# A change to a kernel

A Trainium2 kernel in raw Bass. Each change is traced through the code before it is run; then its result is given, and at the end why.

## The inputs

From the reference program:

~~~python
D_MODEL = 1024
BATCH = 1
SEQ = 1024
DEPTH = 2
HEAD_DIM = 128
HEADS_PER_GROUP = 4
ATT_PATTERNS = ((128, 1), (512, 4), (2048, 16))
N_GROUPS = 3
N_ATT_HEADS = N_GROUPS * HEADS_PER_GROUP
ATT_QKV_WIDTH = N_ATT_HEADS * HEAD_DIM
ATT_OUT_WIDTH = HEADS_PER_GROUP * HEAD_DIM
ATT_BLOCK = 64
NEG_INF = -1e30
LRU_WIDTH = D_MODEL
LRU_BLOCKS = 4
LRU_BLOCK_WIDTH = LRU_WIDTH // LRU_BLOCKS
CONV_WIDTH = 4
CONV_LEFT = 2
RG_C = 8.0
NORM_EPS = 1e-6
IN_WIDTH = 3 * ATT_QKV_WIDTH + ATT_OUT_WIDTH + 2 * LRU_WIDTH + 2 * D_MODEL
kernel_name = "hybrid_dilated_attn_rglru_encoder"
_drawn_inputs = setup_inputs
def setup_inputs(seed: int = 0) -> dict:
    key = jax.random.key(seed)
    ks = jax.random.split(key, 16)
    f32 = jnp.float32
    nrm = lambda k, shp, scale: jax.random.normal(k, shp, f32) * scale
    a_init = jax.random.uniform(ks[11], (DEPTH, 2, LRU_WIDTH), f32, 0.9, 0.999)
    p0 = a_init ** (1.0 / RG_C)
    return {
        "x": nrm(ks[0], (BATCH, SEQ, D_MODEL), 1.0),
        "norm_g": 1.0 + nrm(ks[1], (DEPTH, D_MODEL), 0.1),
        "w_in": nrm(ks[2], (DEPTH, D_MODEL, IN_WIDTH), D_MODEL ** -0.5),
        "b_gate": nrm(ks[3], (DEPTH, 2 * D_MODEL), 0.1),
        "conv_w": nrm(ks[4], (DEPTH, CONV_WIDTH, LRU_WIDTH), CONV_WIDTH ** -0.5),
        "conv_b": nrm(ks[5], (DEPTH, LRU_WIDTH), 0.05),
        "rg_w_a": nrm(ks[6], (DEPTH, 2, LRU_BLOCKS, LRU_BLOCK_WIDTH, LRU_BLOCK_WIDTH), LRU_BLOCK_WIDTH ** -0.5),
        "rg_b_a": nrm(ks[7], (DEPTH, 2, LRU_WIDTH), 0.1),
        "rg_w_x": nrm(ks[8], (DEPTH, 2, LRU_BLOCKS, LRU_BLOCK_WIDTH, LRU_BLOCK_WIDTH), LRU_BLOCK_WIDTH ** -0.5),
        "rg_b_x": nrm(ks[9], (DEPTH, 2, LRU_WIDTH), 0.1),
        "rg_lam": jnp.log(p0) - jnp.log1p(-p0),
        "w_o_att": nrm(ks[12], (DEPTH, ATT_OUT_WIDTH, D_MODEL), ATT_OUT_WIDTH ** -0.5),
        "w_o_lru": nrm(ks[13], (DEPTH, LRU_WIDTH, D_MODEL), LRU_WIDTH ** -0.5),
        "w_out": nrm(ks[14], (DEPTH, D_MODEL, D_MODEL), D_MODEL ** -0.5),
        "final_g": 1.0 + nrm(ks[15], (D_MODEL,), 0.1),
    }
def setup_inputs(seed=0):
    import zlib
    import numpy as np
    out = dict(_drawn_inputs(seed))
    spreads = {}
    factors = {'rg_b_a': 5.793, 'rg_b_x': 3.164}
    for name, (base, spread) in spreads.items():
        noise = np.random.default_rng([zlib.crc32(name.encode()), seed]).standard_normal(out[name].shape)
        drawn = base * np.exp(spread * noise) if base else spread * noise
        out[name] = __import__('jax').numpy.asarray(drawn.astype(out[name].dtype))
    for name, factor in factors.items():
        out[name] = (out[name] * factor).astype(out[name].dtype)
    return out
~~~

## The kernel

This version passes the check below. Parts that the changes do not touch are left out, as marked.

~~~python
from contextlib import ExitStack
import numpy as np
import concourse.bass as bass
from concourse import mybir
ALU = mybir.AluOpType
ACT = mybir.ActivationFunctionType
F32 = mybir.dt.float32
F32R = mybir.dt.float32r
P = 128
D_MODEL, SEQ, DEPTH = 1024, 1024, 2
KT = D_MODEL // P
HALF = 512
HEADS_PER_GROUP, N_GROUPS, HEAD_DIM = 4, 3, 128
# ... lines 14 to 16 left out
DILATION = (1, 4, 16)
WINDOW_HALF = 64
BLOCKS, BLOCK_W, CONV_W = 4, 256, 4
TPB = BLOCK_W // P
# ... lines 21 to 27 stand in the diff
def phases(**n):
    return {name: n.get(name, 0) for name, _ in PHASES}
JOBS = phases(PRE=2, LRU=6, LRUL=8, LMIX=4, LMIXL=4, QK=2, ATT=10, ATTL=10, AMIX=4, AMIXL=2, WOUT=2, WOUTL=2)
N_JOBS = sum(JOBS[name] * times for name, times in PHASES)
class Count:
    def __init__(self, sem, per, head=0, by=1):
        self.sem, self.per, self.head, self.by = sem, per, head, by
# ... lines 35 to 39 left out
    def after(self, l, phase, i, k):
        return (l * self.layer + i * self.per[phase] + (self.start[phase] + k)) * self.by + self.head
# ... lines 42 to 59 left out
N_STATS = 24
SCORES_AT, VT_AT, PT_AT = [0, 6, 11], [4, 9, 13], 15
# ... lines 62 to 67 stand in the diff
    x = lambda b: [("w_in", x_at + (TPB * b + t) * P) for t in range(TPB)]
    gate = lambda which, m: ("w_in", gate_at + which * D_MODEL + m * P)
# ... lines 70 to 79 left out
        jobs += [qkv(0, 0, h + 1), qkv(1, 0, h + 1)] if h + 1 < HEADS_PER_GROUP else [gate(0, 0), gate(0, 1)]
    for i in range(KT // 2):
# ... lines 82 to 88 stand in the diff
            names[0] += 1
            return ctx.enter_context(nc.semaphore(name))
        def count(name, head=0, by=1, **per):
            return Count(sem(name), phases(**per), head, by)
        def counts(name, head=0, by=1, **per):
            return Count(sem(name), per, head, by)
        half_jobs = {name: n // 2 for name, n in JOBS.items()}
        dense = dict(JOBS, LRU=4, LRUL=6)
        raw_in = [counts(f"raw_in{p}", by=16, **half_jobs) for p in range(2)]
        w_hi = counts("w_hi", **JOBS)
        w_lo = counts("w_lo", head=2, **JOBS)
# ... lines 100 to 117 stand in the diff
        xl_dve = count("xl_dve", PRE=KT // 2)
        xl_pool = count("xl_pool", PRE=KT // 2)
        fin_ready = sem("fin_ready")
        x_kept = count("x_kept", by=16, PRE=KT)
# ... lines 122 to 128 stand in the diff
        decay_ready = count("decay_ready", LRU=4, LRUL=4)
        half_decay = count("half_decay", LRU=4, LRUL=4)
# ... lines 131 to 150 left out
        asm_start = count("asm_start", ATT=1, ATTL=1)
        ya_hi = count("ya_hi", ATT=1, ATTL=1)
# ... lines 153 to 159 stand in the diff
        out_done = sem("out_done")
        KB = 1024
        base = (nc.sbuf_base + 63) // 64 * 64
        at = [base]
        def place(name, shape, dtype=F32, offset=None):
            size = int(np.prod(shape[1:])) * 4
            if offset is None:
                offset = at[0]
                at[0] += (size + 31) // 32 * 32
            assert offset + size <= nc.sbuf_usable_end, (name, offset + size)
            return nc.alloc_sbuf_tensor_at(name, shape, dtype, offset=offset)
# ... lines 171 to 174 left out
        wh = place("wh", [P, 2, KT * P], F32R)
        wl = place("wl", [P, 2, KT * P], F32R)
        xh = place("xh", [P, KT, SEQ], F32R)
        xl = place("xl", [P, KT, SEQ], F32R)
        m_at = region(32)
        stream = place("stream", [P, KT, SEQ], offset=m_at)
# ... lines 181 to 184 left out
        y_at = region(64)
        yh = place("yh", [P, KT, SEQ], F32R, offset=y_at)
        yl = place("yl", [P, KT, SEQ], F32R, offset=y_at + 32 * KB)
        yah = place("yah", [P, ATT_KT, SEQ], F32R, offset=y_at)
# ... lines 189 to 194 stand in the diff
        root1 = place("root1", [P, 2, SEQ], offset=t_at + 16 * KB)
        gated1 = place("gated1", [P, 2, SEQ], offset=t_at + 24 * KB)
# ... lines 197 to 199 left out
        vT = place("vT", [P, SEQ], offset=t_at + 8 * KB)
        pT = place("pT", [P, 3, HALF], offset=t_at + 12 * KB)
# ... lines 202 to 213 stand in the diff
        par_all = place("par_all", [P, DEPTH, N_PAR])
        par = place("par", [P, N_PAR])
# ... lines 216 to 222 stand in the diff
        rowmax = place("rowmax", [P, N_STATS])
# ... lines 224 to 227 left out
        pair = [ctx.enter_context(nc.psum_tensor(f"pair{n}", [P, SEQ], F32)) for n in range(4)]
# ... lines 229 to 234 left out
        def hold(engine, semaphore, value):
            if not isinstance(value, int):
                value = engine.to_reg(value)
            engine.wait_ge(started, 1)
            engine.wait_ge(semaphore, value)
        def one(i):
            return slice(i, i + 1) if isinstance(i, int) else bass.ds(i, 1)
        def col(table, i):
            return table[:, one(i)]
        def tile_of(tensor, i):
            return tensor[:, i, :] if isinstance(i, int) else tensor[:, bass.ds(i, 1), :].rearrange("p a s -> p (a s)")
# ... lines 246 to 267 left out
            return ap.rearrange("p (j b n) -> p j b n", b=2, j=8)
# ... lines 269 to 279 stand in the diff
                j = l * N_JOBS + i * JOBS[phase] + (start + k)
                hold(sp, w_lo.sem, w_lo.after(l, phase, i, k - 1))
                src = blocks[j] if isinstance(j, int) else blocks[bass.ds(j, 1)].rearrange("a p c -> (a p) c")
                sp.dma_start(raw[:, k % 2, 0:width], src[:, 0:width]).then_inc(raw_in[k % 2].sem, 16)
            def keep_stream(l):
                hold(sp, sumsq_step.sem, sumsq_step.after(l, "PRE", 0, 0))
                for n in range(KT):
                    sp.dma_start(kept[n], stream[:, n, :]).then_inc(x_kept.sem, 16)
            def load_old(l, phase, i):
                for p in range(2):
                    if phase == "WOUT":
                        hold(sp, pair_free[p].sem, pair_free[p].after(l, phase, i, 0))
# ... lines 292 to 372 left out
            for n in range(KT):
                sp.wait_ge(fin_ready, n + 1)
                sp.dma_start(outT[n], stream[:, n, :]).then_inc(out_done, 16)
            sp.wait_ge(out_done, 16 * KT)
        @block.scalar
        def _(act):
            def split_hi(l, phase, i, k, width=KT * P):
                r = raw_in[k % 2]
                act.wait_ge(r.sem, r.after(l, phase, i, k // 2 + 1))
# ... lines 382 to 402 stand in the diff
            def rec_tanh(l, phase, i, b, o):
# ... lines 404 to 408 left out
                act.activation(to[:, t, :], pair[q][:], ACT.Tanh, scale=0.5, bias=col(half, bias_at))\
                    .then_inc(pair_free[q].sem, 1)
            def rec_decay(l, phase, i, b, d):
                root = (root0, root1)[d]
                for t in range(2):
                    q = (2 + d * 4 + t * 2) % 4
                    act.wait_ge(pair_free[q].sem, pair_free[q].after(l, phase, i, RG_FREES[d * 4 + t * 2]))
# ... lines 416 to 432 left out
            def merge_gate(l, branch, m, p):
                act.activation(tile_of(stream, m) if branch else gate[:, p, :], pair[p][:], ACT.Tanh, scale=0.5,
                               bias=col(half, m + (HALF_GATT, HALF_GLRU)[branch])).then_inc(pair_free[p].sem, 1)
# ... lines 436 to 524 left out
            def attention(l, phase, h, last):
# ... lines 526 to 547 left out
                else:
# ... lines 549 to 551 left out
                    split_next(l, phase, h, 1)
# ... lines 553 to 581 stand in the diff
                lru(l, "LRUL", 0, 3, True)
# ... lines 583 to 601 left out
                split_merged(l, 7)
                with act.Fori(0, 3) as i:
# ... lines 604 to 613 stand in the diff
            pool.memset(ones[:], 1.0).then_inc(w_lo.sem, 1)
            pool.memset(negmax[:], 0.0).then_inc(started, 1)
            def low(to, full, high, signal):
                pool.tensor_tensor(to, full, high.bitcast(F32), ALU.subtract).then_inc(signal.sem, 1)
            def split_lo(l, phase, i, k, width=KT * P):
                pool.wait_ge(w_hi.sem, w_hi.after(l, phase, i, k + 1))
                low(wl[:, k % 2, 0:width], raw[:, k % 2, 0:width], wh[:, k % 2, 0:width], w_lo)
# ... lines 621 to 629 left out
            def lru(l, phase, i, b, last):
                for k in range(2, 6):
                    split_lo(l, phase, i, k)
                if last:
                    for k in (6, 7):
                        split_lo(l, phase, i, k)
                    split_lo(l, "LMIX", 0, 0)
                else:
                    for t in range(2):
                        split_next(l, phase, i, t)
                        low_xc(l, phase, i, b + 1, t)
                for t in range(2):
# ... lines 642 to 665 stand in the diff
                lru(l, "LRUL", 0, 3, True)
# ... lines 667 to 685 left out
                with pool.Fori(0, 3) as i:
                    for k in (2, 3):
# ... lines 688 to 697 stand in the diff
                        add_square(p, sq_ready.after(l, "WOUT", i, p + 1), sumsq_step.after(l, "WOUT", i, p))
# ... lines 699 to 701 left out
        def _(dve):
            for n, s in enumerate([pair_free[0], pair_free[1], pair_free[2], pair_free[3], bank_free[0], bank_free[1],
# ... lines 704 to 711 stand in the diff
                                  rinv[:].unsqueeze(2).broadcast_to([P, KT, P]), ALU.mult).then_inc(norm_step.sem, 1)
# ... lines 713 to 735 stand in the diff
                    instruction.then_inc(par_step.sem, 1)
                    n[0] += 1
                    dve.wait_ge(par_step.sem, par_step.after(l, "PRE", 0, n[0]))
                lam = par[:, PAR_LAM:PAR_LAM + 2 * KT]
                step(dve.tensor_scalar(half[:], par[:, PAR_GATE:PAR_GATE + N_HALF], 0.5, None, ALU.mult))
                step(dve.scalar_tensor_tensor(out=lam_t[:, 0, :], in0=lam, scalar=-1.0, in1=lam, op0=ALU.mult,
                                              op1=ALU.max))
                step(dve.tensor_scalar(lam_t[:, 5, :], lam, -1.0, 0.0, ALU.mult, ALU.max))
                dve.wait_ge(lam_exp.sem, lam_exp.after(l, "PRE", 0, 1))
                step(dve.tensor_scalar(lam_t[:, 2, :], lam_t[:, 1, :], 2.0, None, ALU.add))
                step(dve.reciprocal(lam_t[:, 3, :], lam_t[:, 2, :]))
                step(dve.tensor_tensor(lam_t[:, 2, :], lam_t[:, 3, :], lam_t[:, 1, :], ALU.mult))
                step(dve.tensor_tensor(lam_t[:, 3, :], lam_t[:, 2, :], lam_t[:, 2, :], ALU.mult))
                step(dve.tensor_scalar(lam_t[:, 4, :], lam_t[:, 3, :], 1.0 / 17, None, ALU.mult))
                for odd in range(15, 1, -2):
                    step(dve.scalar_tensor_tensor(out=lam_t[:, 4, :], in0=lam_t[:, 4, :], scalar=1.0 / odd,
                                                  in1=lam_t[:, 3, :], op0=ALU.add, op1=ALU.mult))
                step(dve.scalar_tensor_tensor(out=lam_t[:, 4, :], in0=lam_t[:, 4, :], scalar=1.0, in1=lam_t[:, 2, :],
                                              op0=ALU.add, op1=ALU.mult))
                step(dve.scalar_tensor_tensor(out=lam_t[:, 3, :], in0=lam_t[:, 4, :], scalar=2.0, in1=lam_t[:, 5, :],
                                              op0=ALU.mult, op1=ALU.add))
                step(dve.tensor_scalar(decay_k[:], lam_t[:, 3, :], -4.0, None, ALU.mult))
                step(dve.tensor_scalar(half_k[:], lam_t[:, 3, :], 2.0, None, ALU.mult))
                assert n[0] == 20
# ... lines 760 to 774 stand in the diff
                for t in range(2):
                    dve.wait_ge(silu_tanh.sem, silu_tanh.after(l, phase, i, t + 1))
                    dve.scalar_tensor_tensor(out=silu[:, t, :], in0=silu[:, t, :], scalar=1.0, in1=pair[t][:],
                                             op0=ALU.add, op1=ALU.mult).then_inc(pair_free[t].sem, 1)
                for d in range(2):
                    for t in range(2):
                        o = d * 4 + t * 2 + 1
                        q = (2 + o) % 4
                        dve.wait_ge(pair_free[q].sem, pair_free[q].after(l, phase, i, RG_FREES[o]))
                        gated = (gated0, gated1)[d]
                        dve.scalar_tensor_tensor(out=gated[:, t, :], in0=gated[:, t, :], scalar=1.0, in1=xc[:, t, :],
                                                 op0=ALU.add, op1=ALU.mult).then_inc(rec_step.sem, 1)
# ... lines 787 to 853 left out
            def attention(l, phase, h, last):
# ... lines 855 to 879 left out
                token = by_group(2, acc[:])
                dve.tensor_tensor(token, token, in_group(2, pair[3][:]), ALU.add).then_inc(pair_free[3].sem, 1)
                if last:
                    combine(den_in, den_step, l, phase, h, ALU.add)
                dve.wait_ge(pair_free[3].sem, pair_free[3].after(l, phase, h, 2))
                dve.tensor_tensor(acc[:], acc[:], silu_a[:], ALU.mult).then_inc(asm_step.sem, 1)
                dve.wait_ge(asm_step.sem, asm_step.after(l, phase, h, 2))
                dve.wait_ge(rden_in.sem, rden_in.after(l, phase, h, 1))
                dve.tensor_tensor(acc[:], acc[:], rden[:], ALU.mult).then_inc(asm_step.sem, 1)
                dve.wait_ge(ya_hi.sem, ya_hi.after(l, phase, h, 1))
                slot = HEADS_PER_GROUP - 1 if last else h
# ... lines 891 to 910 stand in the diff
                    lru(l, "LRU", b, b, False)
                lru(l, "LRUL", 0, 3, True)
# ... lines 913 to 919 left out
                attention(l, "ATTL", 0, True)
                with dve.Fori(0, 3) as i:
# ... lines 922 to 932 stand in the diff
                for p in range(2):
                    add_residual(l, "WOUTL", 0, p, KT - 2 + p)
            normalise(DEPTH, final=True)
        @block.tensor
        def _(pe):
            def product(out, k, high, low, ks, begin=True, end=True, ready=None):
                for n in ks:
                    if ready:
                        ready(n)
                    columns = slice(n * P, (n + 1) * P)
                    for w, x, first, final in ((wh, high, True, False), (wh, low, False, False), (wl, high, False, True)):
                        for s in range(2):
                            token = slice(s * HALF, (s + 1) * HALF)
                            e = pe.matmul(out[:, token], w[:, k % 2, columns], x[:, n, token],
                                          start=begin and first and n == ks[0],
                                          stop=end and final and n == ks[-1])
                return e
            def dense(l, phase, i, k, use, high=xh, low=xl, tiles=KT, done=None, ready=None):
                pe.wait_ge(w_lo.sem, w_lo.after(l, phase, i, k + 1))
# ... lines 952 to 967 stand in the diff
                pe.wait_ge(w_lo.sem, w_lo.after(l, phase, i, k + 1))
                for t in range(2):
                    for which in range(2):
# ... lines 971 to 973 left out
                        for n in range(TPB):
                            at_w = which * 2 * BLOCK_W + n * BLOCK_W + t * P
                            for w, x, first, final in ((wh, yh, True, False), (wh, yl, False, False),
                                                       (wl, yh, False, True)):
                                for s in range(2):
                                    token = slice(s * HALF, (s + 1) * HALF)
                                    if isinstance(b, int):
                                        moving = x[:, b * TPB + n, token]
                                    else:
                                        moving = x[:, bass.ds(b * TPB + n, 1), token].rearrange("p a s -> p (a s)")
# ... lines 984 to 1000 stand in the diff
                    dense(l, phase, i, k, k // 2 + 1)
# ... lines 1002 to 1004 left out
            def score(l, phase, h, g):
                for n, u in enumerate(UNITS_OF[g]):
                    use = SCORES_AT[g] + n
                    bank_use(l, phase, h, use)
                    for _, kind, idx, column, width, stat in UNITS[u]:
# ... lines 1010 to 1017 left out
                        else:
                            first, end = idx * length, (idx + 1) * length
# ... lines 1020 to 1075 left out
            def attention(l, phase, h, last):
# ... lines 1077 to 1100 left out
                if last:
                    output(l, phase, h, last)
                    dense(l, phase, h, 9, 5)
# ... lines 1104 to 1118 stand in the diff
                    for k in range(2):
# ... lines 1120 to 1126 left out
                hold(pe, pair_free[2].sem, pair_free[2].after(l, "QK", 0, 0))
# ... lines 1128 to 1130 left out
                hold(pe, ya_lo.sem, ya_lo.after(l, "AMIX", 0, 0))
                with pe.Fori(0, 3) as i:
                    for k in range(2):
                        dense(l, "AMIX", i, k, 0, yah, yal, ATT_KT)
                    for k in range(2, 4):
# ... lines 1136 to 1149 stand in the diff
        start[name] = total
# ... lines 1151 to 1158 left out
def _columns(v):
    return v.reshape(-1, KT, P).transpose(2, 0, 1).reshape(P, -1)
def _bias_tables():
# ... lines 1162 to 1168 left out
    for (g, kind), at in BIAS_AT.items():
        delta = np.abs({"mid": mid, "edge": edge, "full": full}[kind])
        for h in range(HEADS_PER_GROUP):
            bias = -slopes[g * HEADS_PER_GROUP + h] * (delta * DILATION[g]).astype(np.float32)
            table[h, :, at:at + delta.shape[1]] = np.where(delta <= WINDOW_HALF, bias, np.float32(MASKED))
    return table
def kernel(x, norm_g, w_in, b_gate, conv_w, conv_b, rg_w_a, rg_b_a, rg_w_x, rg_b_x, rg_lam, w_o_att, w_o_lru, w_out,
# ... lines 1176 to 1181 left out
    blocks = np.zeros((DEPTH * N_JOBS, P, KT * P), np.float32)
    for l in range(DEPTH):
        for j, what in enumerate(job_columns()):
# ... lines 1185 to 1188 left out
            else:
# ... lines 1190 to 1202 stand in the diff
    nc = bacc.Bacc("TRN2", target_bir_lowering=False, num_devices=1, dynamic_dma_scratch_size=1024)
    args = [nc.dram_tensor(name, a.shape, mybir.dt.from_np(a.dtype), kind="ExternalInput").ap()
            for name, a in arrays.items()]
    out = nc.dram_tensor("outT", (KT, P, SEQ), F32, kind="ExternalOutput").ap()
# ... lines 1207 to 1209 left out
~~~

## The check

Each version is built for the chip and then run in the instruction-level simulator with its race detector on. The run must end, and the outputs must be finite and agree with the reference within bounds. A version can fail by a data race, a semaphore race, a deadlock, NaN or inf, wrong values, a read of memory that it has not written, or a refusal by the build. The simulator fills memory that was never written with NaN and refuses most reads of bytes that still belong to an earlier tile.

## Change 1, to the kernel above

~~~diff
--- before.py
+++ after.py
@@ -21,7 +21,7 @@
 EPS = 1e-6
 SCALE = float(HEAD_DIM) ** -0.5
 MASKED = -1e30
-PAR_NORM, PAR_CONV, PAR_CONV_B, PAR_GATE, PAR_RGA, PAR_RGX, PAR_LAM, N_PAR = 0, 8, 40, 48, 64, 80, 96, 112
+PAR_CONV, PAR_CONV_B, PAR_GATE, PAR_RGA, PAR_RGX, PAR_LAM, N_PAR = 0, 32, 40, 56, 72, 88, 104
 HALF_GATT, HALF_GLRU, HALF_RGA, HALF_RGX, N_HALF = 0, 8, 16, 32, 48
 PHASES = (("PRE", 1), ("LRU", 3), ("LRUL", 1), ("LMIX", 2), ("LMIXL", 1), ("QK", 1), ("ATT", 3), ("ATTL", 1),
           ("AMIX", 3), ("AMIXL", 1), ("WOUT", 3), ("WOUTL", 1))
@@ -62,6 +62,9 @@
 BANK_USES = PT_AT + N_UNITS
 BIAS_AT = {(0, "mid"): 0, (0, "edge"): 256, (1, "mid"): 384, (1, "edge"): 640, (2, "full"): 768}
 N_BIAS = 896
+ML_POOL = (3, 6)
+ML_DVE = tuple(m for m in range(KT) if m not in ML_POOL)
+SPREAD_AT = 3
 def job_columns():
     x_at, glru_at = 3 * QKV + ATT_OUT, 3 * QKV + ATT_OUT + D_MODEL
     gate_at = glru_at + D_MODEL
@@ -82,7 +85,7 @@
         jobs += [("w_o_att", (2 * i + t) * P) for t in range(2)]
         jobs += [gate(0, 2 * i + 2), gate(0, 2 * i + 3)] if 2 * i + 2 < KT else []
     return jobs + [("w_out", m * P) for m in range(KT)]
-def build(nc, xT, blocks, params, final_g, bias_table, identity, outT):
+def build(nc, xT, blocks, params, norm_table, bias_table, identity, outT):
     with ExitStack() as ctx:
         names = [0]
         def sem(name):
@@ -100,18 +103,21 @@
         job_done = counts("job_done", **dense)
         rg_done = count("rg_done", LRU=8, LRUL=8)
         norm_done = count("norm_done", PRE=2)
+        x_used = count("x_used", PRE=KT - 1)
         pair_free = [
-            count("pair_free0", head=1, PRE=2, LRU=4, LRUL=5, LMIX=2, LMIXL=2, QK=1, ATT=5, ATTL=5, AMIX=2, AMIXL=1,
+            count("pair_free0", head=1, PRE=1, LRU=4, LRUL=5, LMIX=2, LMIXL=2, QK=1, ATT=5, ATTL=5, AMIX=2, AMIXL=1,
                   WOUT=1, WOUTL=1),
             count("pair_free1", head=1, PRE=1, LRU=4, LRUL=5, LMIX=2, LMIXL=2, QK=1, ATT=6, ATTL=6, AMIX=2, AMIXL=1,
                   WOUT=1, WOUTL=1),
-            count("pair_free2", head=1, LRU=2, LRUL=2),
-            count("pair_free3", head=1, LRU=2, LRUL=2, ATT=2, ATTL=2),
+            count("pair_free2", head=1, PRE=1, LRU=2, LRUL=2),
+            count("pair_free3", head=1, PRE=1, LRU=2, LRUL=2, ATT=2, ATTL=2),
         ]
         bank_free = [count(f"bank_free{n}", head=1, ATT=BANK_USES // 2, ATTL=BANK_USES // 2) for n in range(2)]
         x_in = [sem(f"x_in{n}") for n in range(KT)]
         sq_ready = count("sq_ready", head=KT, WOUT=2, WOUTL=2)
         sumsq_step = count("sumsq_step", head=KT + 1, WOUT=2, WOUTL=2, AMIXL=1)
+        xg_hi = count("xg_hi", head=KT, WOUT=2, WOUTL=2)
+        xg_lo = count("xg_lo", head=KT, WOUT=2, WOUTL=2)
         norm_step = count("norm_step", PRE=2)
         xf_ready = count("xf_ready", PRE=KT)
         xh_ready = count("xh_ready", PRE=KT)
@@ -122,7 +128,8 @@
         par_step = count("par_step", PRE=20)
         lam_exp = count("lam_exp", PRE=1)
         conv_init = count("conv_init", PRE=2, LRU=2)
-        conv_step = count("conv_step", PRE=4, LRU=4)
+        x_scaled = count("x_scaled", PRE=1)
+        conv_step = count("conv_step", PRE=6, LRU=4)
         xc_hi = count("xc_hi", PRE=2, LRU=2)
         xc_lo = count("xc_lo", PRE=2, LRU=2)
         silu_tanh = count("silu_tanh", LRU=2, LRUL=2, ATT=1, ATTL=1)
@@ -153,7 +160,8 @@
         ya_lo = count("ya_lo", ATT=1, ATTL=1)
         mix_done = count("mix_done", AMIX=2, AMIXL=2)
         mh_ready = count("mh_ready", AMIXL=KT)
-        ml_ready = count("ml_ready", AMIXL=KT)
+        ml_dve = count("ml_dve", AMIXL=len(ML_DVE))
+        ml_pool = count("ml_pool", AMIXL=len(ML_POOL))
         xold_in = [count(f"xold_in{p}", by=16, WOUT=1, WOUTL=1) for p in range(2)]
         const_in = sem("const_in")
         started = sem("started")
@@ -189,6 +197,11 @@
         yal = place("yal", [P, ATT_KT, SEQ], F32R, offset=y_at + 16 * KB)
         scores = place("scores", [P, N_UNITS, HALF], offset=y_at + 32 * KB)
         values = place("values", [P, N_GROUPS, KT, P], offset=y_at + 32 * KB + N_UNITS * 2 * KB)
+        mh = place("mh", [P, KT, SEQ], F32R, offset=y_at + 32 * KB)
+        ml = place("ml", [P, KT, SEQ], F32R, offset=y_at)
+        xf = place("xf", [P, 4, SEQ], offset=y_at + 16 * KB)
+        xs = place("xs", [P, 2, SEQ], offset=y_at + 48 * KB)
+        lam_t = place("lam_t", [P, 6, 2 * KT], offset=y_at + 60 * KB)
         t_at = region(32)
         xc = place("xc", [P, 2, SEQ], offset=t_at)
         silu = place("silu", [P, 2, SEQ], offset=t_at + 8 * KB)
@@ -202,12 +215,10 @@
         acc = place("acc", [P, SEQ], offset=t_at + 20 * KB)
         rden = place("rden", [P, SEQ], offset=t_at + 24 * KB)
         silu_a = place("silu_a", [P, SEQ], offset=t_at + 28 * KB)
-        xf = place("xf", [P, 2, SEQ], offset=t_at)
         xold = place("xold", [P, 2, SEQ], offset=t_at + 8 * KB)
         sq = place("sq", [P, 2, SEQ], offset=t_at + 16 * KB)
         sumsq = place("sumsq", [P, SEQ], offset=t_at + 24 * KB)
         diag = place("diag", [P, KT, P], offset=t_at + 28 * KB)
-        lam_t = place("lam_t", [P, 6, 2 * KT], offset=t_at + 8 * KB)
         bias = place("bias", [P, N_BIAS])
         ident = place("ident", [P, P])
         ones = place("ones", [P, P])
@@ -216,7 +227,7 @@
         half = place("half", [P, N_HALF])
         decay_k = place("decay_k", [P, 2 * KT])
         half_k = place("half_k", [P, 2 * KT])
-        gfin = place("gfin", [P, KT])
+        norm_g = place("norm_g", [P, (DEPTH + 1) * KT])
         eps = place("eps", [P, 1])
         rms = place("rms", [P, KT])
         rinv = place("rinv", [P, KT])
@@ -269,11 +280,9 @@
         block = ctx.enter_context(nc.Block())
         @block.sync
         def _(sp):
-            for n in range(KT):
-                sp.dma_start(stream[:, n, :], xT[n]).then_inc(x_in[n], 16)
             sp.dma_start(ident[:], identity).then_inc(const_in, 16)
             sp.dma_start(par_all[:], params).then_inc(const_in, 16)
-            sp.dma_start(gfin[:], final_g).then_inc(const_in, 16)
+            sp.dma_start(norm_g[:], norm_table).then_inc(const_in, 16)
             sp.dma_start(bias[:], bias_table[0]).then_inc(bias_in.sem, 16)
             def load(l, phase, i, k, width=KT * P):
                 start = JOBS_START[phase]
@@ -382,21 +391,29 @@
                 act.activation(wh[:, k % 2, 0:width], raw[:, k % 2, 0:width], ACT.Copy).then_inc(w_hi.sem, 1)
             def job(l, phase, i, k):
                 act.wait_ge(job_done.sem, job_done.after(l, phase, i, k))
-            def normalise(l, final=False):
+            def root_mean_square(l):
                 act.wait_ge(norm_done.sem, norm_done.after(l, "PRE", 0, 1))
-                act.activation(rms[:], pair[0][:, 0:KT], ACT.Sqrt, bias=eps[:], scale=1.0 / D_MODEL)\
-                    .then_inc(pair_free[0].sem, 1)
-                if final:
-                    return
-                for k in range(KT):
-                    act.wait_ge(xf_ready.sem, xf_ready.after(l, "PRE", 0, k + 1))
-                    act.activation(xh[:, k, :], xf[:, k % 2, :], ACT.Copy).then_inc(xh_ready.sem, 1)
+                act.activation(rms[:], pair[2][:, 0:KT], ACT.Sqrt, bias=eps[:], scale=1.0 / D_MODEL)\
+                    .then_inc(pair_free[2].sem, 1)
+            def take_x(l, t):
+                job(l, "PRE", 0, t + 1)
+                act.activation(xs[:, t, :], pair[t][:], ACT.Copy).then_inc(pair_free[t].sem, 1)
+            def xn_hi(l, k):
+                if k < KT - 1:
+                    act.wait_ge(x_used.sem, x_used.after(l, "PRE", 0, k + 1))
+                else:
+                    job(l, "PRE", 0, 2)
+                act.wait_ge(xf_ready.sem, xf_ready.after(l, "PRE", 0, k + 1))
+                act.activation(xh[:, k, :], xf[:, k % 4, :], ACT.Copy).then_inc(xh_ready.sem, 1)
             def start_conv(l, phase, i, b, t):
                 c = b * TPB + t
-                act.activation(xc[:, t, :], pair[t][:], ACT.Identity, scale=col(par, c + (PAR_CONV + 2 * KT)),
+                act.activation(xc[:, t, :], xs[:, t, :] if phase == "PRE" else pair[t][:], ACT.Identity, scale=col(par, c + (PAR_CONV + 2 * KT)),
                                bias=col(par, c + PAR_CONV_B)).then_inc(conv_init.sem, 1)
             def split_xc(l, phase, i, b, t, frees):
-                act.wait_ge(pair_free[t].sem, pair_free[t].after(l, phase, i, frees))
+                if phase == "PRE":
+                    act.wait_ge(conv_step.sem, conv_step.after(l, phase, i, 3 * t + 3))
+                else:
+                    act.wait_ge(pair_free[t].sem, pair_free[t].after(l, phase, i, frees))
                 act.activation(tile_of(yh, b * TPB + t), xc[:, t, :], ACT.Copy).then_inc(xc_hi.sem, 1)
             def square(tile, p, step, n):
                 act.activation(sq[:, p, :], tile, ACT.Square).then_inc(sq_ready.sem, 1)
@@ -553,29 +570,44 @@
                     assemble(l, phase, h)
             def split_merged(l, m):
                 act.wait_ge(mix_done.sem, mix_done.after(l, "AMIX", 0, m + 1))
-                act.activation(xh[:, m, :], stream[:, m, :], ACT.Copy, scale=0.5).then_inc(mh_ready.sem, 1)
-            def square_new(l, phase, i, p, n):
+                act.activation(mh[:, m, :], stream[:, m, :], ACT.Copy).then_inc(mh_ready.sem, 1)
+            def gain_hi(tile, n, gain):
+                act.activation(tile_of(xh, n), tile, ACT.Copy, scale=col(norm_g, gain)).then_inc(xg_hi.sem, 1)
+            def take_new(l, phase, i, p, n):
                 act.wait_ge(pair_free[p].sem, pair_free[p].after(l, phase, i, 1))
+                gain_hi(tile_of(stream, n), n, l * KT + (KT + n))
                 act.wait_ge(sumsq_step.sem, sumsq_step.after(l, phase, i, p - 1))
                 square(tile_of(stream, n), p, sq_ready, n)
             for n in range(KT):
+                act.dma_start(stream[:, n, :], xT[n]).then_inc(x_in[n], 16)
+            act.wait_ge(const_in, 48)
+            for n in range(KT):
                 act.wait_ge(x_in[n], 16)
+                gain_hi(stream[:, n, :], n, n)
                 if n >= 2:
                     act.wait_ge(sumsq_step.sem, n)
                 square(stream[:, n, :], n % 2, sq_ready, n)
-            act.wait_ge(const_in, 48)
             with act.Fori(0, DEPTH) as l:
                 split_hi(l, "PRE", 0, 0)
                 split_hi(l, "PRE", 0, 1)
-                normalise(l)
                 act.wait_ge(par_step.sem, par_step.after(l, "PRE", 0, 3))
                 act.activation(lam_t[:, 1, :], lam_t[:, 0, :], ACT.Exp, scale=-1.0).then_inc(lam_exp.sem, 1)
+                take_x(l, 0)
+                split_hi(l, "LRU", 0, 0)
+                root_mean_square(l)
                 act.wait_ge(par_step.sem, par_step.after(l, "PRE", 0, 20))
+                for k in range(KT):
+                    xn_hi(l, k)
+                    if k == 1:
+                        act.wait_ge(x_scaled.sem, x_scaled.after(l, "PRE", 0, 1))
+                        start_conv(l, "PRE", 0, 0, 0)
+                    if k == 3:
+                        take_x(l, 1)
+                        split_hi(l, "LRU", 0, 1)
+                act.wait_ge(pair_free[3].sem, pair_free[3].after(l, "PRE", 0, 1))
+                start_conv(l, "PRE", 0, 0, 1)
                 for t in range(2):
-                    job(l, "PRE", 0, t + 1)
-                    start_conv(l, "PRE", 0, 0, t)
-                    split_hi(l, "LRU", 0, t)
-                    split_xc(l, "PRE", 0, 0, t, (2, 1)[t])
+                    split_xc(l, "PRE", 0, 0, t, 0)
                 act.wait_ge(x_kept.sem, x_kept.after(l, "PRE", 0, KT))
                 with act.Fori(0, 3) as b:
                     lru(l, "LRU", b, b, False)
@@ -604,10 +636,10 @@
                     for p in range(2):
                         job(l, "WOUT", i, p + 1)
                         split_next(l, "WOUT", i, p)
-                        square_new(l, "WOUT", i, p, i * 2 + p)
+                        take_new(l, "WOUT", i, p, i * 2 + p)
                 for p in range(2):
-                    square_new(l, "WOUTL", 0, p, KT - 2 + p)
-            normalise(DEPTH, final=True)
+                    take_new(l, "WOUTL", 0, p, KT - 2 + p)
+            root_mean_square(DEPTH)
         @block.gpsimd
         def _(pool):
             pool.memset(eps[:], EPS).then_inc(w_lo.sem, 1)
@@ -642,24 +674,23 @@
                     low_y(l, phase, i, b, t)
                 if last:
                     split_lo(l, "LMIX", 0, 1)
-            def clear_sum(value):
+            def clear_sum():
                 pool.memset(sumsq[:], 0.0).then_inc(sumsq_step.sem, 1)
-                pool.wait_ge(sumsq_step.sem, value)
             def add_square(p, have, prior):
                 pool.wait_ge(sq_ready.sem, have)
                 pool.wait_ge(sumsq_step.sem, prior)
                 pool.tensor_tensor(sumsq[:], sumsq[:], sq[:, p, :], ALU.add).then_inc(sumsq_step.sem, 1)
-            clear_sum(1)
-            for n in range(KT):
-                add_square(n % 2, n + 1, n + 1)
+            clear_sum()
             with pool.Fori(0, DEPTH) as l:
                 split_lo(l, "PRE", 0, 0)
                 split_lo(l, "PRE", 0, 1)
+                split_lo(l, "LRU", 0, 0)
                 for k in range(1, KT, 2):
                     pool.wait_ge(xh_ready.sem, xh_ready.after(l, "PRE", 0, k + 1))
-                    low(xl[:, k, :], xf[:, 1, :], xh[:, k, :], xl_pool)
+                    low(xl[:, k, :], xf[:, k % 4, :], xh[:, k, :], xl_pool)
+                    if k == 3:
+                        split_lo(l, "LRU", 0, 1)
                 for t in range(2):
-                    split_lo(l, "LRU", 0, t)
                     low_xc(l, "PRE", 0, 0, t)
                 with pool.Fori(0, 3) as b:
                     lru(l, "LRU", b, b, False)
@@ -688,10 +719,14 @@
                         split_lo(l, "AMIX", i, k)
                     for k in (0, 1):
                         split_next(l, "AMIX", i, k, ATT_OUT)
-                hold(pool, mix_done.sem, mix_done.after(l, "AMIXL", 0, 1))
-                clear_sum(sumsq_step.after(l, "AMIXL", 0, 1))
-                for k in (0, 1):
-                    split_lo(l, "WOUT", 0, k)
+                split_lo(l, "WOUT", 0, 0)
+                hold(pool, job_done.sem, job_done.after(l, "AMIXL", 0, 2))
+                for n, m in enumerate(ML_POOL):
+                    pool.wait_ge(mh_ready.sem, mh_ready.after(l, "AMIXL", 0, m + 1))
+                    low(ml[:, m, :], stream[:, m, :], mh[:, m, :], ml_pool)
+                    if n == 0:
+                        split_lo(l, "WOUT", 0, 1)
+                clear_sum()
                 with pool.Fori(0, 3) as i:
                     for p in range(2):
                         split_next(l, "WOUT", i, p)
@@ -704,8 +739,12 @@
                                    y_lo, asm_step]):
                 dve.memset(rowmax[:, n:n + 1], 0.0).then_inc(s.sem, 1)
             dve.wait_ge(const_in, 48)
+            def gain_lo(tile, n, gain):
+                dve.scalar_tensor_tensor(out=tile_of(xl, n), in0=tile, scalar=col(norm_g, gain),
+                                         in1=tile_of(xh, n).bitcast(F32), op0=ALU.mult, op1=ALU.subtract)\
+                    .then_inc(xg_lo.sem, 1)
             def normalise(l, final=False):
-                dve.wait_ge(pair_free[0].sem, pair_free[0].after(l, "PRE", 0, 1))
+                dve.wait_ge(pair_free[2].sem, pair_free[2].after(l, "PRE", 0, 1))
                 dve.reciprocal(rinv[:], rms[:]).then_inc(norm_step.sem, 1)
                 dve.wait_ge(norm_step.sem, norm_step.after(l, "PRE", 0, 1))
                 dve.tensor_tensor(diag[:], ident[:].unsqueeze(1).broadcast_to([P, KT, P]),
@@ -713,23 +752,25 @@
                 dve.wait_ge(norm_done.sem, norm_done.after(l, "PRE", 0, 2))
                 if final:
                     for k in range(KT):
-                        dve.scalar_tensor_tensor(out=stream[:, k, :], in0=stream[:, k, :], scalar=gfin[:, k:k + 1],
-                                                 in1=pair[1][:], op0=ALU.mult, op1=ALU.mult).then_inc(fin_ready, 1)
+                        dve.scalar_tensor_tensor(out=stream[:, k, :], in0=stream[:, k, :],
+                                                 scalar=col(norm_g, DEPTH * KT + k), in1=pair[3][:],
+                                                 op0=ALU.mult, op1=ALU.mult).then_inc(fin_ready, 1)
                     return
-                dve.wait_ge(par_step.sem, par_step.after(l, "PRE", 0, 1))
-                for k in range(KT + 1):
-                    if k < KT:
-                        if k == 3 or k == 5 or k == 7:
-                            dve.wait_ge(xl_pool.sem, xl_pool.after(l, "PRE", 0, k // 2))
-                        elif k % 2 == 0 and k:
-                            dve.wait_ge(xl_dve.sem, xl_dve.after(l, "PRE", 0, k // 2))
-                        dve.scalar_tensor_tensor(out=xf[:, k % 2, :], in0=stream[:, k, :],
-                                                 scalar=par[:, PAR_NORM + k:PAR_NORM + k + 1], in1=pair[1][:],
-                                                 op0=ALU.mult, op1=ALU.mult).then_inc(xf_ready.sem, 1)
-                    if k % 2 == 1:
+                dve.wait_ge(pair_free[0].sem, pair_free[0].after(l, "PRE", 0, 1))
+                dve.tensor_tensor(xs[:, 0, :], xs[:, 0, :], pair[3][:], ALU.mult).then_inc(x_scaled.sem, 1)
+                for k in range(KT):
+                    if k >= 4 and k % 2:
+                        dve.wait_ge(xl_pool.sem, xl_pool.after(l, "PRE", 0, k // 2 - 1))
+                    elif k >= 4:
+                        dve.wait_ge(xl_dve.sem, xl_dve.after(l, "PRE", 0, k // 2 - 1))
+                    dve.scalar_tensor_tensor(out=xf[:, k % 4, :], in0=stream[:, k, :], scalar=col(norm_g, l * KT + k),
+                                             in1=pair[3][:], op0=ALU.mult, op1=ALU.mult).then_inc(xf_ready.sem, 1)
+                    if k % 2:
                         dve.wait_ge(xh_ready.sem, xh_ready.after(l, "PRE", 0, k))
-                        dve.tensor_tensor(xl[:, k - 1, :], xf[:, 0, :], xh[:, k - 1, :].bitcast(F32), ALU.subtract)\
-                            .then_inc(xl_dve.sem, 1)
+                        dve.tensor_tensor(xl[:, k - 1, :], xf[:, (k - 1) % 4, :], xh[:, k - 1, :].bitcast(F32),
+                                          ALU.subtract).then_inc(xl_dve.sem, 1)
+                dve.wait_ge(pair_free[1].sem, pair_free[1].after(l, "PRE", 0, 1))
+                dve.tensor_tensor(xs[:, 1, :], xs[:, 1, :], pair[3][:], ALU.mult).then_inc(pair_free[3].sem, 1)
             def prepare(l):
                 n = [1]
                 def step(instruction):
@@ -760,15 +801,17 @@
             def conv(l, phase, i, b, t):
                 c = b * TPB + t
                 dve.wait_ge(conv_init.sem, conv_init.after(l, phase, i, t + 1))
+                taken = phase == "PRE"
+                x = xs[:, t, :] if taken else pair[t][:]
                 for n, tap in enumerate((0, 1, 3)):
                     shift = tap - 2
                     lo, hi = max(0, -shift), SEQ - max(0, shift)
                     if n:
-                        dve.wait_ge(conv_step.sem, conv_step.after(l, phase, i, 2 * t + n))
-                    dve.scalar_tensor_tensor(out=xc[:, t, lo:hi], in0=pair[t][:, lo + shift:hi + shift],
+                        dve.wait_ge(conv_step.sem, conv_step.after(l, phase, i, (3 if taken else 2) * t + n))
+                    dve.scalar_tensor_tensor(out=xc[:, t, lo:hi], in0=x[:, lo + shift:hi + shift],
                                              scalar=col(par, c + (PAR_CONV + tap * KT)), in1=xc[:, t, lo:hi],
                                              op0=ALU.mult, op1=ALU.add)\
-                        .then_inc((conv_step, conv_step, pair_free[t])[n].sem, 1)
+                        .then_inc((conv_step, conv_step, conv_step if taken else pair_free[t])[n].sem, 1)
             def lru(l, phase, i, b, last):
                 def after(k):
                     dve.wait_ge(rec_step.sem, rec_step.after(l, phase, i, k))
@@ -891,20 +934,27 @@
                 dve.scalar_tensor_tensor(out=tile_of(yal, slot), in0=acc[:], scalar=0.5,
                                          in1=tile_of(yah, slot).bitcast(F32), op0=ALU.mult, op1=ALU.subtract)\
                     .then_inc(ya_lo.sem, 1)
-            def split_merged(l, m):
+            def merged_lo(l, m):
                 dve.wait_ge(mh_ready.sem, mh_ready.after(l, "AMIXL", 0, m + 1))
-                dve.scalar_tensor_tensor(out=xl[:, m, :], in0=stream[:, m, :], scalar=0.5,
-                                         in1=xh[:, m, :].bitcast(F32), op0=ALU.mult, op1=ALU.subtract)\
-                    .then_inc(ml_ready.sem, 1)
+                dve.tensor_tensor(ml[:, m, :], stream[:, m, :], mh[:, m, :].bitcast(F32), ALU.subtract)\
+                    .then_inc(ml_dve.sem, 1)
             def add_residual(l, phase, i, p, n):
                 dve.wait_ge(job_done.sem, job_done.after(l, phase, i, p + 1))
                 dve.wait_ge(xold_in[p].sem, xold_in[p].after(l, phase, i, 1))
-                dve.tensor_tensor(tile_of(stream, n), xold[:, p, :], pair[p][:], ALU.add)\
-                    .then_inc(pair_free[p].sem, 1)
+                dve.scalar_tensor_tensor(out=tile_of(stream, n), in0=pair[p][:], scalar=0.5, in1=xold[:, p, :],
+                                         op0=ALU.mult, op1=ALU.add).then_inc(pair_free[p].sem, 1)
+                dve.wait_ge(xg_hi.sem, xg_hi.after(l, phase, i, p + 1))
+                gain_lo(tile_of(stream, n), n, l * KT + (KT + n))
+            for n in range(KT):
+                dve.wait_ge(xg_hi.sem, n + 1)
+                gain_lo(stream[:, n, :], n, n)
+                dve.wait_ge(sq_ready.sem, n + 1)
+                dve.wait_ge(sumsq_step.sem, n + 1)
+                dve.tensor_tensor(sumsq[:], sumsq[:], sq[:, n % 2, :], ALU.add).then_inc(sumsq_step.sem, 1)
             with dve.Fori(0, DEPTH) as l:
                 dve.tensor_copy(par[:], tile_of(par_all, l)).then_inc(par_step.sem, 1)
+                prepare(l)
                 normalise(l)
-                prepare(l)
                 for t in range(2):
                     conv(l, "PRE", 0, 0, t)
                 with dve.Fori(0, 3) as b:
@@ -922,11 +972,9 @@
                     for p in range(2):
                         mix_att(l, "AMIX", i, p, i * 2 + p)
                 for p in range(2):
-                    for m in range(3 * p, 3 * p + 3):
-                        split_merged(l, m)
                     mix_att(l, "AMIXL", 0, p, KT - 2 + p)
-                split_merged(l, 6)
-                split_merged(l, 7)
+                for m in ML_DVE:
+                    merged_lo(l, m)
                 with dve.Fori(0, 3) as i:
                     for p in range(2):
                         add_residual(l, "WOUT", i, p, i * 2 + p)
@@ -952,16 +1000,19 @@
                 q = pair_free[k % 2]
                 pe.wait_ge(q.sem, q.after(l, phase, i, use))
                 product(pair[k % 2], k, high, low, range(tiles), ready=ready).then_inc(job_done.sem, 1)
-            def normalise(l):
+            def sum_squares(l):
                 pe.wait_ge(sumsq_step.sem, sumsq_step.after(l, "PRE", 0, 0))
-                pe.wait_ge(pair_free[0].sem, pair_free[0].after(l, "PRE", 0, 0))
+                for n in range(2):
+                    pe.wait_ge(bank_free[n].sem, bank_free[n].after(l, "PRE", 0, 0))
+                pe.wait_ge(pair_free[2].sem, pair_free[2].after(l, "PRE", 0, 0))
                 for n in range(KT):
-                    e = pe.matmul(pair[0][:, n:n + 1], sumsq[:, n * P:(n + 1) * P], ones[:, 0:1], start=True, stop=True)
+                    e = pe.matmul(pair[2][:, n:n + 1], sumsq[:, n * P:(n + 1) * P], ones[:, 0:1], start=True, stop=True)
                 e.then_inc(norm_done.sem, 1)
+            def spread_inverse(l):
                 pe.wait_ge(norm_step.sem, norm_step.after(l, "PRE", 0, 2))
-                pe.wait_ge(pair_free[1].sem, pair_free[1].after(l, "PRE", 0, 0))
+                pe.wait_ge(pair_free[3].sem, pair_free[3].after(l, "PRE", 0, 0))
                 for n in range(KT):
-                    e = pe.matmul(pair[1][:, n * P:(n + 1) * P], ones[:], diag[:, n, :], start=True, stop=True)
+                    e = pe.matmul(pair[3][:, n * P:(n + 1) * P], ones[:], diag[:, n, :], start=True, stop=True)
                 e.then_inc(norm_done.sem, 1)
             def rg(l, phase, i, b, d):
                 k = 2 + d
@@ -984,17 +1035,13 @@
                                     e = pe.matmul(pair[(2 + o) % 4][:, token], w[:, k % 2, at_w:at_w + P], moving,
                                                   start=first and n == 0, stop=final and n == TPB - 1)
                         e.then_inc(rg_done.sem, 1)
-            def lru(l, phase, i, b, last):
+            def lru(l, phase, i, b, last, ready=None):
                 for k in range(2):
-                    dense(l, phase, i, k, 0)
+                    dense(l, phase, i, k, 0, ready=ready if k == 0 else None)
                 if last:
                     pe.wait_ge(xc_lo.sem, xc_lo.after(l, "LRUL", 0, 0))
                 else:
                     pe.wait_ge(xc_lo.sem, xc_lo.after(l, phase, i, 0))
-                if last or isinstance(b, int):
-                    pass
-                for n in range(2):
-                    pe.wait_ge(bank_free[n].sem, bank_free[n].after(l, "PRE", 0, 0))
                 rg(l, phase, i, b, 0)
                 rg(l, phase, i, b, 1)
                 for k in range(4, JOBS[phase]):
@@ -1104,15 +1151,38 @@
                 else:
                     dense(l, phase, h, 9, 4)
                     output(l, phase, h, last)
+            def out_job(l, i):
+                pe.wait_ge(w_lo.sem, w_lo.after(l, "WOUT", i, 1))
+                pe.wait_ge(pair_free[0].sem, pair_free[0].after(l, "WOUT", i, 0))
+                for w, x in ((wh, mh), (wl, mh), (wh, ml)):
+                    for n in range(KT):
+                        if x is ml:
+                            ready, at = (ml_pool, ML_POOL) if n in ML_POOL else (ml_dve, ML_DVE)
+                            pe.wait_ge(ready.sem, ready.after(l, "AMIXL", 0, at.index(n) + 1))
+                        elif w is wh:
+                            pe.wait_ge(mh_ready.sem, mh_ready.after(l, "AMIXL", 0, n + 1))
+                        for s in range(2):
+                            token = slice(s * HALF, (s + 1) * HALF)
+                            e = pe.matmul(pair[0][:, token], w[:, 0, n * P:(n + 1) * P], x[:, n, token],
+                                          start=w is wh and x is mh and n == 0, stop=x is ml and n == KT - 1)
+                e.then_inc(job_done.sem, 1)
             with pe.Fori(0, DEPTH) as l:
-                normalise(l)
+                def xg_ready(n):
+                    pe.wait_ge(xg_lo.sem, xg_lo.after(l, "PRE", 0, n + 1 - KT))
                 def xn_ready(n):
                     s = (xl_dve, xl_pool)[n % 2]
                     pe.wait_ge(s.sem, s.after(l, "PRE", 0, n // 2 + 1))
-                dense(l, "PRE", 0, 0, 1, ready=xn_ready)
-                dense(l, "PRE", 0, 1, 0)
+                dense(l, "PRE", 0, 0, 0, ready=xg_ready)
+                sum_squares(l)
+                pe.wait_ge(w_lo.sem, w_lo.after(l, "PRE", 0, 2))
+                pe.wait_ge(pair_free[1].sem, pair_free[1].after(l, "PRE", 0, 0))
+                for n in range(KT):
+                    if n == SPREAD_AT:
+                        spread_inverse(l)
+                    product(pair[1], 1, xh, xl, [n], begin=n == 0, end=n == KT - 1)\
+                        .then_inc((job_done if n == KT - 1 else x_used).sem, 1)
                 with pe.Fori(0, 3) as b:
-                    lru(l, "LRU", b, b, False)
+                    lru(l, "LRU", b, b, False, xn_ready)
                 lru(l, "LRUL", 0, 3, True)
                 hold(pe, y_lo.sem, y_lo.after(l, "LMIX", 0, 0))
                 with pe.Fori(0, 2) as i:
@@ -1136,14 +1206,13 @@
                         dense(l, "AMIX", i, k, 1)
                 for k in range(2):
                     dense(l, "AMIXL", 0, k, 0, yah, yal, ATT_KT)
-                def merged_ready(n):
-                    pe.wait_ge(ml_ready.sem, ml_ready.after(l, "AMIXL", 0, n + 1))
                 with pe.Fori(0, 3) as i:
-                    for k in range(2):
-                        dense(l, "WOUT", i, k, 0, ready=merged_ready if k == 0 else None)
+                    out_job(l, i)
+                    dense(l, "WOUT", i, 1, 0, mh, ml)
                 for k in range(2):
-                    dense(l, "WOUTL", 0, k, 0)
-            normalise(DEPTH)
+                    dense(l, "WOUTL", 0, k, 0, mh, ml)
+            sum_squares(DEPTH)
+            spread_inverse(DEPTH)
 def _starts(per):
     start, total = {}, 0
     for name, times in PHASES:
@@ -1190,13 +1259,13 @@
                 part = _block(named[what[0]][l][:, what[1]:what[1] + P])
                 blocks[l * N_JOBS + j, :, 0:part.shape[1]] = part
     params = np.stack([np.concatenate([_columns(np.asarray(v)[l]) for v in
-                                       (norm_g, conv_w, conv_b, b_gate, rg_b_a, rg_b_x, rg_lam)], axis=1)
+                                       (conv_w, conv_b, b_gate, rg_b_a, rg_b_x, rg_lam)], axis=1)
                        for l in range(DEPTH)], axis=1)
     arrays = {
         "xT": np.ascontiguousarray(np.asarray(x)[0].T).reshape(KT, P, SEQ),
         "blocks": blocks,
         "params": np.ascontiguousarray(params),
-        "final_g": np.ascontiguousarray(_columns(np.asarray(final_g))),
+        "norm_table": np.ascontiguousarray(_columns(np.concatenate([np.asarray(norm_g), np.asarray(final_g)[None]]))),
         "bias_table": _bias_tables(),
         "identity": np.eye(P, dtype=np.float32),
     }
~~~

### Trace

1. The hunks, in order.
   - Constants: `PAR_NORM` goes and the params offsets shift. `ML_POOL`, `ML_DVE` and `SPREAD_AT` are new.
   - Counts: `x_used`, `xg_hi`, `xg_lo`, `x_scaled`, `ml_dve` and `ml_pool` are new. Each `pair_free` now has PRE=1, and `conv_step` has PRE=6.
   - SBUF: `mh`, `ml` and `xs` are new in the y region, and `xf` (now 4 tiles) and `lam_t` move there. `gfin` becomes `norm_g`, 24 columns.
   - Sync: the `xT` loads go to the scalar queue.
   - Scalar: `root_mean_square`, `take_x`, `xn_hi`, `gain_hi`, `take_new`, and a new PRE order.
   - Pool: `xf[:, k % 4]`, the `ml` tiles 3 and 6, and `clear_sum` without its wait.
   - Vector: the initial sums, `gain_lo`, `merged_lo`, the 0.5 moved into `add_residual`, and `prepare` before `normalise`, from which a `par_step` wait is dropped.
   - Tensor: `sum_squares` on `pair[2]`, `spread_inverse` on `pair[3]`, and `out_job`.
   - Host: the params order and `norm_table`.

2. Params columns: conv_w 32, conv_b 8, gate 16, rg_b_a 16, rg_b_x 16, lam 16. The starts are 0, 32, 40, 56, 72, 88 and the end is 104, which equals the new constants. `norm_table` has 3*8 = 24 columns, and index `l*KT+KT+n` reaches 8+8+7 = 23. Both fit.

3. Initial sums. Pool's clear makes `sumsq_step` 1. Vector's add n waits for n+1, so n=0 needs 1 and n=7 needs 8; the end value is 9, the head `KT + 1`. The square at n=2 reuses sq slot 0 after `sumsq_step` 2, meaning add 0 is done; n=7 waits for 7, so add 5 on slot 1 is done. `norm_g` is read after `const_in` 48 on both scalar and vector, three loads of 16. Closed.

4. Is `xg_lo` counted right? PE waits `after(l, "PRE", 0, n+1-KT)`: with head 8 and l=0 that is n+1. For l=1 it adds 3*2+2 = 8, so 9 to 16, the increments of WOUT and WOUTL. Correct.

5. Can `xn_hi` overwrite a tile that PRE job 1 still needs? Each product n<7 increments `x_used` and k waits for k+1; k=7 waits for job 2. Every overwrite follows its product. The low half follows through `xh_ready`.

6. Ring of four `xf` tiles. k=4 waits for `xl_dve` 1 (tile 0), k=5 for `xl_pool` 1 (tile 1), k=6 for `xl_dve` 2, k=7 for `xl_pool` 2. Each names the last reader of its slot. The subtraction at k=1 waits for `xh_ready` 1, which scalar gives after `xf_ready` 1. Sound.

7. Does PRE deadlock? PE stops at n=3 for `norm_step` 2, which needs `rms` and so `norm_done` 1. That comes from `sum_squares`, before n=0 of job 1. Scalar reaches `root_mean_square` after job 1's predecessor, PRE job 0, and one weight split whose raw slot is free once PRE 0 is lowered. Scalar's `take_x(l, 1)` at k=3 needs job 2, and the spread it depends on needs nothing later from scalar. Vector's wait on `pair_free[1]` comes after its eight xf writes; those need scalar's trips only. The chain moves.

8. `xs` and conv. `x_scaled` orders tile 0 and the last `pair_free[3]` increment orders tile 1 before scalar's `start_conv`; vector's conv then waits for `conv_init`. `conv_step` waits are 1, 2 for t=0 and 4, 5 for t=1; the splits wait for 3 and 6. Counts agree with PRE=6.

9. Aliases. `lam_t` at y+60 KB lies in `mh` tile 7 (y+60 to y+64 KB). For l=1 vector writes it after `add_residual` of WOUTL p=1, which waited for `job_done` 2 of that phase, so PE has read `mh`. `xs` covers `mh` tiles 4 and 5 and `xf` covers `ml` tiles 4 to 7; their writes follow PRE jobs on PE, where matmuls complete in program order. `ml` covers `yah` and `yal`: pool holds for AMIXL job 2. Vector's `merged_lo` follows both AMIXL `mix_att` calls, whose waits are left out.

10. `out_job`: start is set only at n=0 of wh*mh, once per bank; stop at n=7 of wh*ml. ML_DVE has six entries and ML_POOL two, matching the counts. Scaling: `mh` is now unhalved and the product is halved in `add_residual`. The value is the same.

11. The reordered vector start of a layer. The code is
    `dve.tensor_copy(par[:], tile_of(par_all, l)).then_inc(par_step.sem, 1)`, then `prepare(l)`, then `normalise(l)`.
    Formerly `normalise(l)` came between and held `dve.wait_ge(par_step.sem, par_step.after(l, "PRE", 0, 1))`. That line is removed. Does `prepare` wait for the copy itself? It begins with `n = [1]`; its first instruction is
    `step(dve.tensor_scalar(half[:], par[:, PAR_GATE:PAR_GATE + N_HALF], 0.5, None, ALU.mult))`.
    The argument is built before `step` runs. Only inside `step` come the increment and the wait, for `n[0]` = 2. So the order on vector is: copy writes `par` columns 0..103 (par_step 1), `tensor_scalar` reads `par` columns 40..87, then the wait for 2. Nothing stands between the write and the read.

12. Can anything earlier cover it? For l=0 the preceding instructions are the initial adds, whose waits concern `xg_hi`, `sq_ready` and `sumsq_step`; none can cover a copy issued later. For l=1 likewise. The copy and the read are on one engine, but the Trainium skill's VectorE page states that the drain between operations does not make a same-engine read-after-write safe and that a semaphore removes the stale read; it reports stale tails. The copy's tail, the columns near 72 to 103, overlaps the read up to column 87. The wait for 2 comes too late. The next step, reading `lam`, is covered by it, but the first is not. The bytes overlap in both layers on every schedule, so a detector sees an unordered pair.

13. Forecast. Counts, aliases, the PRE chain and the scaling hold on the printed lines. The one fault is the unordered write of `par` and read into `half` at the top of each layer, present from the first trip, ahead of any value comparison. The race detector is expected to report it first as a data race.

Verdict before the run: it fails with a data race (chance of passing: 5 in 100).

### Result

The version failed with a data race.

~~~text
RaceCondition: Single-core race (core 0)
READ(par_90) without proper synchronization with prior op WRITE(par_90) which is DVE instruction #25, but this READ is only synchronized with DVE instructions through #22.
Prior Instruction I-3027 : DVE TensorCopy out=[dt.float32@par_90_set:[[104, 128], [1, 104]]] in=[dt.float32@par_all_89_set:R[DVE_tmp_3032][[208, 128], [1, 104]]]  update:S[par_step]++1
Current Instruction I-3034 : DVE TensorScalarPtr out=[dt.float32@half_91_set:[[48, 128], [1, 48]]] in=[dt.float32@par_90_set+40:[[104, 128], [1, 48]], 0.5] op0=AluOpType.mult reverse0=False op1=AluOpType.bypass reverse1=False apply_transpose=False is_tensor_scalar_addr=False is_scalar_tensor_tensor=False is_tensor_tensor_scan=False negate_second_output=False  update:S[par_step]++1
~~~

## Trying a fix

Steps 11 and 12 found this fault. DVE instruction #25 is the `TensorCopy` writing `par_90`; the `TensorScalarPtr` into `half_91` reads it from column 40 but is synchronized only through #22. A wait between copy and `prepare(l)` restores the order.

~~~diff
--- before.py
+++ after.py
@@ -954,4 +954,5 @@
             with dve.Fori(0, DEPTH) as l:
                 dve.tensor_copy(par[:], tile_of(par_all, l)).then_inc(par_step.sem, 1)
+                dve.wait_ge(par_step.sem, par_step.after(l, "PRE", 0, 1))
                 prepare(l)
                 normalise(l)
~~~

`par_step.after(l, "PRE", 0, 1)` is 1, then 21: exactly the copy's increment in each layer. It is already issued, so the wait cannot deadlock, and the total of 20 per layer stays. No space changes. The remaining risk is a second fault hidden behind this early stop, in the y-region aliases or the new `pair` counts; the printed chains appear closed, but some related waits are left out. Chance of passing: 77 in 100.

The patched version passed the check.

The run confirms that the wait closes the pair in both layers under the simulator's race detector, and that nothing behind it fails there; the patched version was not run on a chip. The patch cures the fault with one wait on the copy, which the next read needs. It gives up no part of the change, and the order of `prepare` before `normalise` stays. The printed lines show no second place to mend.

## Why change 1 failed

The rule that decides the case: the drain between two vector operations does not make a same-engine read-after-write safe, as the Trainium skill's VectorE page says, and a wait or an explicit drain has to order the pair. The page measured stale tails on trn2, so a chip could put stale values into `half`; that effect was not run in this kernel.

Before the change, the `par_step` wait for 1 inside `normalise`, which then ran ahead of `prepare`, ordered the copy before every step.

The trace in hindsight. The forecast was right, and by the true cause, as the result and the pass of the patched version bear out.

Step 7 is false where it says of the eight `xf` writes that "those need scalar's trips only". The writes for k=5 and k=7 wait for `xl_pool` 1 and 2, which Pool increments, and those for k=4 and k=6 wait for `xl_dve` 1 and 2. The chain still moves.

Step 9 rested partly on left-out `mix_att` lines. The patched version's pass agrees with the trace's closed counts, aliases and chain in the simulator.

To carry over. When a helper call is moved ahead of another on the same vector queue, check whether the call it now precedes held the wait for a write that the moved call reads, and whether a wrapper's own wait comes before or after its first instruction.
